# A change to a kernel

A Trainium2 kernel in Tile. Each change is traced through the code before it is run; then its result is given, and at the end why.

## The inputs

From the reference program:

~~~python
D_MODEL = 2048
BATCH = 1
SEQ = 512
DEPTH = 1
GDN_HEADS = 8
GDN_DK = 128
GDN_DV = 128
GDN_CONV = 4
GDN_CHUNK = 64
GDN_QK = GDN_HEADS * GDN_DK
GDN_V = GDN_HEADS * GDN_DV
GDN_CONV_CH = 2 * GDN_QK + GDN_V
SWA_HEADS = 16
SWA_KV_HEADS = 4
SWA_HEAD_DIM = 64
SWA_WINDOW = 128
SWA_BLOCK = 128
SWA_Q = SWA_HEADS * SWA_HEAD_DIM
SWA_KV = SWA_KV_HEADS * SWA_HEAD_DIM
REL_BUCKETS = 32
REL_MAX_DIST = 128
EPS = 1e-6
IN_SPLITS = (GDN_QK, GDN_QK, GDN_V, GDN_V, GDN_HEADS, GDN_HEADS,
             SWA_Q, SWA_KV, SWA_KV, SWA_Q, D_MODEL, D_MODEL)
IN_COLS = sum(IN_SPLITS)
kernel_name = "hybrid_gdn_swa_gated_merge_block"
_first_inputs = setup_inputs
_narrow_inputs = setup_inputs
~~~

The reference program's inputs, by name, type and shape:

~~~text
x: float32 [1, 512, 2048]
c: float32 [1, 2048]
w_ada: float32 [1, 2048, 6144]
b_ada: float32 [1, 6144]
norm_gain: float32 [1, 2048]
w_in: float32 [1, 2048, 10768]
conv_w: float32 [1, 4, 3072]
a_log: float32 [1, 8]
dt_bias: float32 [1, 8]
gdn_norm_gain: float32 [1, 128]
q_norm_gain: float32 [1, 64]
k_norm_gain: float32 [1, 64]
sinks: float32 [1, 16]
rel_bias: float32 [32, 16]
w_branch_gdn: float32 [1, 1024, 2048]
w_branch_swa: float32 [1, 1024, 2048]
w_out: float32 [1, 2048, 2048]
~~~

## The kernel

This version passes the check below. Parts that the changes do not touch are left out, as marked.

~~~python
from contextlib import ExitStack
import concourse.bass as bass
import concourse.tile as tile
from concourse import mybir
from concourse._compat import with_exitstack
F32 = mybir.dt.float32
F32R = mybir.dt.float32r
I32 = mybir.dt.int32
AF = mybir.ActivationFunctionType
ALU = mybir.AluOpType
AX = mybir.AxisListType
PSUM = bass.MemoryType.PSUM
DRAM = bass.MemoryType.DRAM
P = 128
T = 512
NT = T // P
D = 2048
KT = D // P
GH = 8
SH = 16
KVH = 4
HD = 64
EPS = 1e-6
QA, KA, VA, ZA, BA = 0, 1024, 2048, 3072, 4096
QB, KB, ZB, GLA, GLB = 4112, 5136, 5648, 6672, 8720
NEG = -1e30
NS4, NS2 = 22, 6
PXU = 6
NORM = {2: (0, 1), 3: (2, 3)}
LATE, EARLY, LAG = 44, 1, 2
WAIT, WAIT2, SOLVE = 3, 4, (1300.0, 1300.0)
POOL = ((0, 84),)
STAGES = ((0, 2), (2, 2), (4, 2), (6, 2), (8, 2), (10, 2), (12, 4))
ADA = ["VAVAVAVV", "AVAVAVVV", "AVAVAVAV"]
@with_exitstack
def tile_hybrid_block(
    ctx: ExitStack,
    tc: tile.TileContext,
    x, c, w_ada, b_ada, norm_gain, w_in, conv_w, a_log, dt_bias, gdn_norm_gain,
    q_norm_gain, k_norm_gain, sinks, rel_bias, w_branch_gdn, w_branch_swa, w_out,
    cst, out,
):
    nc = tc.nc
    V, S, G, TE, SY = nc.vector, nc.scalar, nc.gpsimd, nc.tensor, nc.sync
    x, out = x[0], out[0]
    w_ada, w_in, w_out = w_ada[0], w_in[0], w_out[0]
    w_bg, w_bs = w_branch_gdn[0], w_branch_swa[0]
    kp = ctx.enter_context(tc.tile_pool(name="kp", bufs=1))
    hp = ctx.enter_context(tc.tile_pool(name="hp", bufs=1))
    wp = ctx.enter_context(tc.tile_pool(name="wp", bufs=3))
    sp = ctx.enter_context(tc.tile_pool(name="sp", bufs=1))
    tp = ctx.enter_context(tc.tile_pool(name="tp", bufs=2))
    pa = ctx.enter_context(tc.tile_pool(name="pa", bufs=4, space=PSUM))
    pq = ctx.enter_context(tc.tile_pool(name="pq", bufs=4, space=PSUM))
    dp = ctx.enter_context(tc.tile_pool(name="dp", bufs=1, space=DRAM))
    ctx.enter_context(tc.manual_schedule())
    uid = [0]
    def nm(s):
        uid[0] += 1
        return f"{s}_{uid[0]}"
    def s4(name, dt=F32):
        return sp.tile([P, 1024], dt, tag="s4", name=nm(name), bufs=NS4)
    def s2(name, dt=F32):
        return sp.tile([P, 512], dt, tag="s2", name=nm(name), bufs=NS2)
    def hslot(q, w, name, dt=F32):
        return hp.tile([P, 4, 512], dt, tag=f"h{q}{('hi', 'lo')[w]}", name=nm(name))
    def small(name, n, bufs=2):
        return tp.tile([P, n], F32, tag=f"{name}", name=nm(name), bufs=bufs)
    def side(name):
        return pq.tile([P, 512], F32, tag="side", name=nm(name))
    def acc(name):
        return pa.tile([P, 512], F32, tag="acc", name=nm(name))
    def v3(t, a):
        return t.rearrange("p (a n) -> p a n", a=a)
    def flat(t):
        return t.rearrange("p a n -> p (a n)")
    def bc(t, n):
        return t.unsqueeze(len(t.shape)).broadcast_to([*t.shape, n])
    vecs = v3(s4("vecs")[:, 0:256], 2)
    V.memset(vecs, 0.0)
    cs = kp.tile([P, 640], F32, name="cs")
# ... lines 82 to 87 left out
    S.dma_start(cs[:, 128:640], cst[:, 128:640])
    ident = cs[:, 0:128]
    uincl = cs[:, 128:256]
    alow = cs[:, 256:384]
    ones = cs[:, 384:512]
    onehot = cs[0:32, 512:640]
    one = kp.tile([P, 1], F32, name="one")
    V.memset(one, 1.0)
    xt = [[None, None] for _ in range(NT)]
    for hf in range(2):
        for t in range(NT):
            if hf == 0:
                if t % 2 == 0:
                    x2 = v3(flat(hslot(2, t // 2, "x2")), 2)
                xx = x2[:, t % 2]
            else:
                xx = s4("x")
            SY.dma_start(xx, x[t * P:(t + 1) * P, hf * 1024:(hf + 1) * 1024])
            xt[t][hf] = xx
    xss = kp.tile([P, 2, NT], F32, name="xss")
    junk = s4("junk")
    def square(hf, t):
        S.activation(junk, xt[t][hf], AF.Square, accum_out=xss[:, hf, t:t + 1])
    for t in range(NT):
        square(0, t)
    rows = kp.tile([P, 32], F32, name="rows")
    relb = kp.tile([32, 16], F32, name="relb")
    gkrow = kp.tile([P, HD], F32, name="gkrow")
    krow = s2("krow")[:, 0:HD]
    wab = s4("wab")
    V.memset(wab[:, KT * 16:KT * 16 + 96], 0.0)
    def late_loads():
        SY.dma_start(rows[:, 0:8], a_log.broadcast_to([P, 8]))
        SY.dma_start(rows[:, 8:16], dt_bias.broadcast_to([P, 8]))
        SY.dma_start(rows[:, 16:32], sinks.broadcast_to([P, 16]))
        SY.dma_start(relb, rel_bias)
        SY.dma_start(gkrow, q_norm_gain.broadcast_to([P, HD]))
        SY.dma_start(krow, k_norm_gain.broadcast_to([P, HD]))
        SY.dma_start(v3(wab[:, 0:KT * 16], KT), w_in[:, BA:BA + 16].rearrange("(a p) n -> p a n", p=P))
    cols = kp.tile([P, 2, P], F32, name="cols")
    ps = side("ps_cols")
    for i in range(2):
        TE.transpose(ps[:, i * P:(i + 1) * P], vecs[:, i], ident)
    V.tensor_copy(flat(cols), ps[:, 0:256])
    gains = cols[:, 0, 16:32]
    cw = cols[:, 1]
    ghalf = kp.tile([P, 1], F32, name="ghalf")
    def sigmoid(o, xin, tmp):
        V.tensor_scalar(tmp, xin, -1.0, 87.0, op0=ALU.mult, op1=ALU.min)
        S.activation(tmp, tmp, AF.Exp)
        V.tensor_scalar(tmp, tmp, 1.0, None, op0=ALU.add)
        V.reciprocal(o, tmp)
    cc = kp.tile([P, 2, 16], F32, name="cc")
    sigmoid(cc[:, 0], cols[:, 0, 0:16], cc[:, 1])
    V.tensor_tensor(cc[:, 0], cc[:, 0], cols[:, 0, 0:16], op=ALU.mult)
    ccol = cc[:, 0]
    def rsqrt(o, xin, n, scale, eps):
        v = small("rs_v", n)
        t = small("rs_t", n)
        V.tensor_scalar(v, xin, float(scale), float(eps), op0=ALU.mult, op1=ALU.add)
        V.tensor_scalar(t.bitcast(I32), v.bitcast(I32), 1, None, op0=ALU.logical_shift_right)
        V.tensor_scalar(o.bitcast(I32), t.bitcast(I32), -1, 0x5F3759DF, op0=ALU.mult, op1=ALU.add)
        for _ in range(3):
            V.tensor_tensor(t, o, o, op=ALU.mult)
            V.scalar_tensor_tensor(t, t, -0.5, v, op0=ALU.mult, op1=ALU.mult)
            V.scalar_tensor_tensor(o, t, 1.5, o, op0=ALU.add, op1=ALU.mult)
    def split(hi, lo, src, E=V):
        S.copy(hi, src)
        E.tensor_tensor(lo, src, hi.bitcast(F32), op=ALU.subtract)
    def mm3(o, whi, wlo, mhi, mlo, start, stop):
        TE.matmul(o, lhsT=whi, rhs=mhi, start=start, stop=False)
        TE.matmul(o, lhsT=whi, rhs=mlo, start=False, stop=False)
        TE.matmul(o, lhsT=wlo, rhs=mhi, start=False, stop=stop)
    units, halves = [], []
    raws, casts = {}, {}
    lanes = []
    def unit(src, a):
        units.append((src, a))
        return len(units) - 1
    def half(u, view, mm, after=None):
        halves.append((u, view, mm, after))
    def before(s, f):
        u, view, mm, after = halves[s]
        def g(hi, lo):
            f()
            mm(hi, lo)
        halves[s] = (u, view, g, after)
    def by_rows(a, hf):
        return lambda raw: v3(raw, a)[:, hf * (a // 2):(hf + 1) * (a // 2)]
    def by_cols(a, hf):
        n = 512 // a
        return lambda raw: v3(raw, a)[:, :, hf * n:(hf + 1) * n]
    def w_dma(u):
        if u < len(units):
            src, a = units[u]
            raws[u] = wp.tile([P, 1024], F32, tag="wraw", name=nm("wraw"), bufs=3)
            SY.dma_start(v3(raws[u], a), src.rearrange("(a p) n -> p a n", p=P))
    def w_cast(s):
        if s < len(halves):
            u, view = halves[s][:2]
            hi = wp.tile([P, 512], F32R, tag="whi", name=nm("whi"), bufs=4)
            lo = wp.tile([P, 512], F32R, tag="wlo", name=nm("wlo"), bufs=4)
            src = view(raws[u])
            hi, lo = v3(hi, src.shape[1]), v3(lo, src.shape[1])
            split(hi, lo, src, G if any(a <= s < b for a, b in POOL) else V)
            casts[s] = (hi, lo)
    ndma = [0]
    def run(n):
        for _ in range(n):
            s = run.s
            run.s += 1
            while ndma[0] < len(units) and ndma[0] <= halves[min(s + 3, len(halves) - 1)][0] + 1:
                w_dma(ndma[0])
                ndma[0] += 1
            w_cast(s + 2)
            for l_ in list(lanes):
                if next(l_, l_) is l_:
                    lanes.remove(l_)
            u, hf, mm, after = halves[s]
            mm(*casts.pop(s))
            if after:
                after()
    run.s = 0
    cons, rel, hot = [], [], []
    def consumer():
        while True:
            while rel:
                rel.pop(0)()
            if hot:
                hot.pop(0)()
            if cons:
                cons.pop(0)()
            yield
    hhi, hlo = [None] * 4, [None] * 4
    AB = kp.tile([P, 2, KT], F32, name="AB")
    ada_v = w_ada.rearrange("(a p) (s n) -> p a s n", p=P, s=3)
    NP = 64
    wada = {}
    def ada_dma(p):
        if p >= NP:
            return
        j, u = divmod(p, 8)
        if p < 40 and u < 4:
            if u % 2 == 0:
                ada_dma.w2 = v3(flat(hslot(1 if j == 1 else 3, u // 2, "wada")), 2)
            w = ada_dma.w2[:, u % 2]
        else:
            w = s4("wada")
        w = w.rearrange("p (k s n) -> p k s n", k=2, s=2)
        for s_ in range(2):
            SY.dma_start(w[:, :, s_], ada_v[:, 2 * u:2 * u + 2, s_, 256 * j:256 * j + 256])
        wada[p] = w
    def ada_steps():
        for j in range(8):
            who = ADA[min(j, 2)]
            ps = side("ps_mod")
            acc_, px = {}, []
            def add(E, t, col):
                if E == "V":
                    if E in acc_:
                        V.scalar_tensor_tensor(acc_[E], t, col, acc_[E], op0=ALU.mult, op1=ALU.add)
                    else:
                        acc_[E] = v3(s2("accv"), 2)
                        V.tensor_scalar(acc_[E], t, col, None, op0=ALU.mult)
                else:
                    if E not in acc_:
                        acc_[E] = v3(s2("acca"), 2)
                        S.activation(acc_[E], t, AF.Copy, scale=col)
                    else:
                        S.activation(t, t, AF.Copy, scale=col)
                        G.tensor_tensor(acc_[E], acc_[E], t, op=ALU.add)
            for u in range(8):
                w = wada.pop(8 * j + u)
                for i in range(2):
                    add(who[u], w[:, i], ccol[:, 2 * u + i:2 * u + i + 1])
                if j == 0:
                    pass
                elif u > 3:
                    ada_dma(8 * j + u + 8)
                elif u % 2:
                    ada_dma(8 * j + u + 7)
                    ada_dma(8 * j + u + 8)
                if u == PXU:
                    for i in range(2):
                        k = 2 * j + i
                        px.append(side("ps_xT"))
                        hfk, kk = divmod(k * P, 1024)
                        for t in range(NT):
                            TE.transpose(px[i][:, t * P:(t + 1) * P], xt[t][hfk][:, kk:kk + P], ident)
                if j > 0 and u in NORM:
                    for t in NORM[u]:
                        normal(t, 256 * j, 256 * j + 256)
                yield
            sums = [acc_["A"], acc_["V"]] if j == 0 else [acc_["V"]]
            if j > 0:
                V.tensor_tensor(acc_["V"], acc_["V"], acc_["A"], op=ALU.add)
                for _ in range(LAG):
                    yield
            for n, a_ in enumerate(sums):
                for i in range(4):
                    col = 2 * i + n
                    TE.matmul(ps[:, col:col + 1], lhsT=flat(a_)[:, i * P:(i + 1) * P], rhs=one, start=True, stop=True)
            md = small("md", 4)
            V.tensor_reduce(md, ps[:, 0:8].rearrange("p (a n) -> p a n", n=2)[:, :, 0:len(sums)], axis=AX.X, op=ALU.add)
            ks = slice(2 * j, 2 * j + 2)
            V.tensor_tensor(AB[:, :, ks], v3(md, 2), cols[:, 0, 32:64].rearrange("p (w k) -> p w k", w=2)[:, :, ks],
                            op=ALU.add)
            V.scalar_tensor_tensor(AB[:, 1, ks], AB[:, 1, ks], 1.0, gains[:, ks], op0=ALU.add, op1=ALU.mult)
            q, r = divmod(2 * j, 4)
            if r == 0:
                hhi[q] = hslot(q, 0, "hhi", F32R)
                hlo[q] = hslot(q, 1, "hlo", F32R)
            for i in range(2):
                k = 2 * j + i
                a_, b_ = AB[:, 1, k:k + 1], AB[:, 0, k:k + 1]
                hf = s2("hf")
                S.activation(hhi[q][:, r + i], px[i], AF.Identity, scale=a_, bias=b_)
                V.tensor_scalar(hf, px[i], a_, b_, op0=ALU.mult, op1=ALU.add)
                V.tensor_tensor(hlo[q][:, r + i], hf, hhi[q][:, r + i].bitcast(F32), op=ALU.subtract)
            yield
    def th_tile():
        return tp.tile([P, T], F32, tag="th", name=nm("th"), bufs=2)
    def conv_steps(o, src, ct):
        st = {}
        def tap(s):
            wcol = (3 - s) * 24 + ct
            V.scalar_tensor_tensor(st["o"][:, s:], src[:, :T - s], cw[:, wcol:wcol + 1], st["o"][:, s:],
                                   op0=ALU.mult, op1=ALU.add)
        def a():
            st["o"] = o()
            S.activation(st["o"], src, AF.Copy, scale=cw[:, 3 * 24 + ct:3 * 24 + ct + 1])
            tap(1)
            tap(2)
        def b():
            tap(3)
            th = th_tile()
            S.activation(th, st["o"], AF.Tanh, scale=0.5)
            V.scalar_tensor_tensor(st["o"], th, 1.0, st["o"], op0=ALU.add, op1=ALU.mult)
        return [a, b]
    def silu2(o, src):
        th = th_tile()
        S.activation(th, src, AF.Tanh, scale=0.5)
        V.scalar_tensor_tensor(o, th, 1.0, src, op0=ALU.add, op1=ALU.mult)
    zd = dp.tile([4, P, 1024], F32, name="zd")
    oad = dp.tile([8, P, 1024], F32, name="oad")
    tgd = dp.tile([16, P, 1024], F32, name="tgd")
    class Group:
        def __init__(self, g):
            self.g = g
            self.kq, self.vT, self.zs = [None] * 4, [None] * 2, [None] * 2
            order = (KA, QA, ZA, VA)
            self.kinds = (0, 1, 3, 2)
            self.cols = [o + 512 * g + 256 * i for o in order for i in range(2)]
        def dst(self, kind, h):
            if kind == 2:
                if self.vT[h // 2] is None:
                    self.vT[h // 2] = v3(s4("vT"), 2)
                return self.vT[h // 2][:, h % 2]
            if self.kq[h] is None:
                self.kq[h] = v3(s4("kq"), 2)
            return self.kq[h][:, kind]
        def use(self, ci, m, src):
            h, kind = 2 * (ci % 2) + m, self.kinds[ci // 2]
            queue = hot if self.g else cons
            if kind == 3:
                def z():
                    if h % 2 == 0:
                        self.zs[h // 2] = v3(s4("zs"), 2)
                    silu2(self.zs[h // 2][:, h % 2], src)
                def put():
                    SY.dma_start(zd[2 * self.g + h // 2], flat(self.zs[h // 2]))
                queue.extend([z, put] if h % 2 else [z])
            else:
                queue.extend(conv_steps(lambda: self.dst(kind, h), src, self.cols[ci] // P + m))
    def plan_T(w, col, consume, nk=4, tiles=None):
        st = {}
        tiles = tiles or h_tile
        def mm(kq, hf):
            def f(hi, lo):
                if not st:
                    st["ac"] = [acc("acc") for _ in range(2)]
                for m in range(2):
                    ms = slice(m * P, (m + 1) * P)
                    for i in range(2):
                        k = kq * 4 + hf * 2 + i
                        mm3(st["ac"][m], hi[:, i, ms], lo[:, i, ms], *tiles(k), k == 0, k == 4 * nk - 1)
            return f
        def after():
            for m in range(2):
                consume(m, st["ac"][m])
        for kq in range(nk):
            u = unit(w[kq * 512:(kq + 1) * 512, col:col + 256], 4)
            for hf in range(2):
                half(u, by_rows(4, hf), mm(kq, hf), after if kq == nk - 1 and hf == 1 else None)
    def plan_tok(w, col, tile_of, consume, last=False):
        st = {}
        def mm(k):
            def f(hi, lo):
                if not st:
                    while hot:
                        hot.pop(0)()
                    st["ac"] = [acc("acct") for _ in range(NT)]
                st[k] = hi[:, 0], lo[:, 0]
                if last and k == KT - 2:
                    return
                for t in range(NT):
                    tsl = slice(t * P, (t + 1) * P)
                    for k_ in (k - 1, k) if last and k == KT - 1 else (k,):
                        wh, wl = st[k_]
                        sh, sl = (z[:, tsl] for z in tile_of(k_))
                        TE.matmul(st["ac"][t], lhsT=sh, rhs=wh, start=(k_ == 0), stop=False)
                        TE.matmul(st["ac"][t], lhsT=sh, rhs=wl, start=False, stop=False)
                        TE.matmul(st["ac"][t], lhsT=sl, rhs=wh, start=False, stop=(k_ == KT - 1))
                    if k == KT - 1:
                        consume(t, st["ac"][t])
            return f
# ... lines 404 to 407 left out
    def h_tile(k):
        q, r = divmod(k, 4)
        return hhi[q][:, r], hlo[q][:, r]
    g0, g1 = Group(0), Group(1)
    part = {}
    def plan_start():
        last = len(STAGES) - 1
        for si, (k0, nk) in enumerate(STAGES):
            for cp in range(0, 8, 2):
                st = {}
                def mm(ci, ks, st=st, k0=k0, nk=nk):
                    def f(hi, lo):
                        if ci not in st:
                            st[ci] = [acc("acc0") for _ in range(2)]
                        for m in range(2):
                            ms = slice(m * P, (m + 1) * P)
                            for i, k in enumerate(ks):
                                mh_, _ = h_tile(k)
                                TE.matmul(st[ci][m], lhsT=hi[:, i, ms], rhs=mh_, start=(k == k0), stop=False)
                                TE.matmul(st[ci][m], lhsT=lo[:, i, ms], rhs=mh_, start=False, stop=False)
                        for m in range(2):
                            ms = slice(m * P, (m + 1) * P)
                            for i, k in enumerate(ks):
                                _, ml_ = h_tile(k)
                                TE.matmul(st[ci][m], lhsT=hi[:, i, ms], rhs=ml_, start=False,
                                          stop=(k == k0 + nk - 1))
                    return f
                def after(ci, si=si, st=st):
                    def f():
                        def step():
                            if si == 0:
                                part[ci] = v3(s4("part"), 2)
                            for m in range(2):
                                if si == 0:
                                    S.copy(part[ci][:, m], st[ci][m])
                                else:
                                    V.tensor_tensor(part[ci][:, m], st[ci][m], part[ci][:, m], op=ALU.add)
                                if si == last:
                                    g0.use(ci, m, part[ci][:, m])
                        rel.append(step)
                    return f
                ks = slice(k0 * P, (k0 + nk) * P)
                if nk == 2:
                    u = unit(w_in[ks, g0.cols[cp]:g0.cols[cp] + 512], 2)
                    for i in range(2):
                        half(u, by_cols(2, i), mm(cp + i, (k0, k0 + 1)), after(cp + i))
                else:
                    us = [unit(w_in[ks, g0.cols[cp + i]:g0.cols[cp + i] + 256], 4) for i in range(2)]
                    for hf in range(2):
                        for i in range(2):
                            half(us[i], by_rows(4, hf), mm(cp + i, (k0 + 2 * hf, k0 + 2 * hf + 1)),
                                 after(cp + i) if hf else None)
    gv = kp.tile([P, 10, 32], F32, name="gv")
    beta, hbeta, gg, eG, ekd, egl = (gv[:, i] for i in range(6))
    t0, t1, t2, t3 = (gv[:, 6 + i] for i in range(4))
    alr = kp.tile([P, P], F32R, name="alr")
    def hc(t):
        return t.rearrange("p (h c) -> p h c", h=GH)
    def gdn_gates():
        nw = KT * 32
        wabr = s4("wabr", F32R)
        S.copy(wabr[:, nw:nw + 96], wab[:, KT * 16:KT * 16 + 96])
        wab3, wabr3 = v3(wab[:, 0:KT * 16], KT), v3(wabr[:, 0:nw], KT)
        S.copy(wabr3[:, :, 0:16], wab3)
        V.tensor_tensor(wabr3[:, :, 16:32], wab3, wabr3[:, :, 0:16].bitcast(F32), op=ALU.subtract)
        S.copy(alr, alow)
        S.activation(rows[:, 0:8], rows[:, 0:8], AF.Exp)
        yield
        psab = side("ps_ab")
        for k in range(KT):
            q, r = divmod(k, 4)
            ws = wabr[:, 32 * k:32 * k + P]
            TE.matmul(psab, lhsT=ws, rhs=hhi[q][:, r], start=(k == 0), stop=False)
# ... lines 481 to 489 left out
        ab = kp.tile([P, NT, 16], F32, name="ab")
# ... lines 491 to 500 left out
        S.activation(t2, t2, AF.Exp, scale=-1.0)
        V.tensor_scalar(t1, t1, 1.0, None, op0=ALU.add)
        V.reciprocal(beta, t1)
        V.tensor_scalar(hbeta, beta, 0.5, None, op0=ALU.mult)
        V.tensor_scalar(t1, t0, 0.0, None, op0=ALU.max)
        V.tensor_scalar(t3, t2, 2.0, None, op0=ALU.add)
        V.reciprocal(t3, t3)
        V.tensor_tensor(t2, t2, t3, op=ALU.mult)
        V.tensor_tensor(t3, t2, t2, op=ALU.mult)
# ... lines 510 to 514 left out
        V.tensor_tensor(t0, t0, t2, op=ALU.mult)
        V.tensor_tensor(t0, t0, t1, op=ALU.add)
# ... lines 517 to 529 left out
    def gdn_group(gr):
        g, kq, vT = gr.g, gr.kq, gr.vT
        hs = slice(16 * g, 16 * g + 16)
        def gs(t):
            return t[:, hs]
        def g3(t):
            return t.rearrange("p (h c) -> p h c", h=4)
        def decay(c_):
            ugt = s4("ug", F32R)
            ug = ugt.rearrange("p (w h n) -> p w h n", w=2, h=4)
            for w, t in ((0, t1), (1, t0)):
                G.tensor_tensor(ug[:, w], uincl.unsqueeze(1).broadcast_to([P, 4, P]),
                                bc(g3(gs(t))[:, :, c_], P), op=ALU.mult)
            return ugt
        def decay2(ugt):
            psd = side("ps_dec")
            for w in range(2):
                TE.matmul(psd, lhsT=alr, rhs=ugt[:, w * 512:(w + 1) * 512], start=(w == 0), stop=(w == 1))
            dec = s2("dec")
            S.activation(dec, psd, AF.Exp)
            d3 = v3(dec, 4)
            G.affine_select(d3, d3, pattern=[[0, 4], [1, P]], compare_op=ALU.is_ge, fill=0.0,
                            base=0, channel_multiplier=-1)
            return d3
        dec, ugs = {}, {}
        ss = small("ss", 32)
        junkp = tp.tile([P, P], F32, tag="junkp", name=nm("junkp"), bufs=1)
# ... lines 557 to 571 left out
        rr = tp.tile([P, 6, 16], F32, tag="rr", name=nm("rr"), bufs=2)
# ... lines 573 to 575 left out
        V.tensor_tensor(bk, gs(beta), rk, op=ALU.mult)
        V.scalar_tensor_tensor(nbe, bk, -1.0, gs(eG), op0=ALU.mult, op1=ALU.mult)
        V.tensor_tensor(kd, gs(ekd), rk, op=ALU.mult)
# ... lines 579 to 581 left out
        for c_ in range(NT + 1):
# ... lines 583 to 608 left out
        scr = dp.tile([2, 64, 1024], F32, name=nm("scr"))
# ... lines 610 to 621 left out
        for _ in range(WAIT):
            yield
        cost = 0.0
        for j in range(31):
            n, m = 31 - j, j + 1
            tmp = tp.tile([P, 256], F32, tag="slv", name=nm("slv"), bufs=1)
# ... lines 628 to 636 left out
        XN = s4("XN")
# ... lines 638 to 641 left out
        ZM = v3(s4("ZM"), 16)
# ... lines 643 to 645 left out
        for _ in range(WAIT2):
# ... lines 647 to 694 left out
        for c_ in range(NT):
# ... lines 696 to 718 left out
        for c_ in range(NT):
            cs_ = slice(c_ * P, (c_ + 1) * P)
            vn = v3(s2("vn"), 4)
            if c_ > 0:
                pk = side("ps_ks")
                R = v3(s2("R"), 4)
# ... lines 725 to 773 left out
        V.tensor_tensor(os_, os_, rq, op=ALU.mult)
        V.tensor_tensor(os_, os_, rq, op=ALU.mult)
        f = small("of", 16)
        rsqrt(f, os_, 16, 1.0 / P, EPS)
        V.tensor_tensor(f, f, rq, op=ALU.mult)
# ... lines 779 to 792 left out
    vecd = dp.tile([16, P, 384], F32, name="vecd")
    def swa_bias():
        vec = s4("vec")[0:16, 0:384]
        G.memset(vec, NEG)
        psv = side("ps_vec")
        TE.matmul(psv[0:16, 0:P], lhsT=relb, rhs=onehot, start=True, stop=True)
        S.copy(vec[:, 128:256], psv[0:16, 0:P])
        G.dma_start(vecd, vec.unsqueeze(1).broadcast_to([16, P, 384]))
        yield
    qtok = {}
    kvt = []
    sq = kp.tile([P, 20, NT], F32, name="sq")
    rs_ = kp.tile([P, 20, NT], F32, name="rs_")
# ... lines 806 to 809 left out
            def step():
                if ch == 2 and t % 2 == 0:
                    kvt.append(v3(s4("kvt"), 2))
                if ch < 2 and t % 2 == 0:
                    qtok[ch, t // 2] = v3(s4("qtok"), 2)
                S.copy((qtok[ch, t // 2] if ch < 2 else kvt[t // 2])[:, t % 2], a)
            def step2():
                a = (qtok[ch, t // 2] if ch < 2 else kvt[t // 2])[:, t % 2]
                j2 = th_tile()
                S.activation(j2[:, 0:n * HD], a[:, 0:n * HD], AF.Square)
                V.tensor_reduce(sq[:, ch * 8:ch * 8 + n, t], j2[:, 0:n * HD].rearrange("p (h d) -> p h d", d=HD),
                                axis=AX.X, op=ALU.add)
# ... lines 822 to 827 left out
        def turn_keys(kT_):
            for h in range(4):
                pt = side("ps_kT")
                for t in range(NT):
                    TE.transpose(pt[:, t * P:(t + 1) * P],
                                 kd_[t // 2][:, t % 2, h].rearrange("p w d -> p (w d)").bitcast(F32), ident)
                if h % 2 == 0:
                    kT_.append(v3(s4("kT", F32R), 2))
                S.copy(kT_[h // 2][:, h % 2], pt)
                if h % 2 == 1:
                    yield
        def k3(t):
            return kvt[t // 2][:, t % 2, 0:256].rearrange("p (h d) -> p h d", d=HD)
# ... lines 841 to 856 left out
    class Attn:
        def __init__(self, g):
            self.g = g
        def norm(self):
            g = self.g
            rsqrt(flat(rs_[:, 4 * g:4 * g + 4]), flat(sq[:, 4 * g:4 * g + 4]), 16, 1.0 / HD, EPS)
            self.qhl = [s4("qhl", F32R).rearrange("p (t h w d) -> p t h w d", t=2, h=4, w=2) for _ in range(2)]
        def prep(self, ts):
            g = self.g
            for t in ts:
                q3 = qtok[g // 2, t // 2][:, t % 2, (g % 2) * 256:(g % 2 + 1) * 256]
                q3 = q3.rearrange("p (h d) -> p h d", d=HD)
                V.tensor_tensor(q3, q3, bc(rs_[:, 4 * g:4 * g + 4, t], HD), op=ALU.mult)
                qv = self.qhl[t // 2][:, t % 2]
                S.copy(qv[:, :, 0], q3)
                V.tensor_tensor(qv[:, :, 1], q3, qv[:, :, 0].bitcast(F32), op=ALU.subtract)
        def load(self):
            self.bias = v3(s4("bias"), 4)
            SY.dma_start(self.bias, bass.AP(vecd.tensor, vecd.offset + (4 * self.g) * P * 384 + 127,
                                            [[383, P], [P * 384, 4], [1, 256]]))
        def turn_q(self, i):
            if i == 0:
                self.qT = []
            self.qT.append(v3(s4("qT", F32R), 2))
            for h in (2 * i, 2 * i + 1):
                pt = side("ps_qT")
                for t in range(NT):
                    TE.transpose(pt[:, t * P:(t + 1) * P],
                                 self.qhl[t // 2][:, t % 2, h].rearrange("p w d -> p (w d)").bitcast(F32), ident)
                S.copy(self.qT[i][:, h % 2], pt)
        def logits(self, n):
# ... lines 888 to 897 left out
            mx = tp.tile([P, 5, 4], F32, tag="mx", name=nm("mx"), bufs=4)
# ... lines 899 to 907 left out
        def soft(self, n, pe, mx):
            n0 = 128 if n == 0 else 0
            for h in range(4):
                S.activation(pe[:, h, n0:], pe[:, h, n0:], AF.Exp, bias=mx[:, 2, h:h + 1],
                             accum_out=mx[:, 3, h:h + 1])
            S.activation(mx[:, 4], mx[:, 4], AF.Exp)
        def turn(self, n, pe):
            pT = {}
            for kb in range(1 if n == 0 else 0, 2):
                pt = side("ps_pT")
                for h in range(4):
                    TE.transpose(pt[:, h * P:(h + 1) * P], pe[:, h, kb * P:(kb + 1) * P], ident)
                pT[kb] = s2("pT")
                if kb:
                    S.copy(pT[kb], pt)
                else:
                    V.tensor_copy(pT[kb], pt)
            return pT
# ... lines 926 to 941 left out
        def finish(self):
            ob = obT[self.g]
            for i in range(2):
                pt = side("ps_obT")
                for n in range(NT):
                    TE.transpose(pt[:, n * P:(n + 1) * P], self.osb[:, n, i * P:(i + 1) * P], ident)
                V.tensor_tensor(ob[:, i], pt, ob[:, i], op=ALU.mult)
        def store(self):
            SY.dma_start(oad[4 + self.g], flat(obT[self.g]))
    def swa_attend():
# ... lines 952 to 961 left out
        NI = 16
# ... lines 963 to 988 left out
    def plan_z(g):
        zsb = []
        def consume(m, a):
            def step():
                if m == 0:
                    zsb.append(v3(s4("zsb"), 2))
                silu2(zsb[0][:, m], a)
                if m == 1:
                    obT.append(zsb[0])
            hot.append(step)
        plan_T(w_in, ZB + 256 * g, consume)
    def plan_gl(ph, m2):
        st = {}
        def consume(m, a):
            def step():
                if m == 0:
                    st["t"] = v3(s4("tg"), 2)
                S.activation(st["t"][:, m], a, AF.Tanh, scale=0.5)
            def put():
                SY.dma_start(tgd[ph * 8 + m2], flat(st["t"]))
            hot.extend([step, put] if m else [step])
        plan_T(w_in, (GLB if ph else GLA) + 256 * m2, consume)
    opair = {}
    def load_branches():
        for i in range(8):
            o_ = s4("oT")
            SY.dma_start(o_, oad[i])
            yield
            yield
            h_, l_ = s4("oh", F32R), s4("ol", F32R)
            for hf in range(2):
                hs = slice(hf * 512, (hf + 1) * 512)
                split(h_[:, hs], l_[:, hs], o_[:, hs])
                yield
            opair[i] = (v3(h_, 2), v3(l_, 2))
# ... lines 1024 to 1026 left out
        def tiles(ph):
            def f(k):
                h_, l_ = opair[4 * ph + k // 2]
                return h_[:, k % 2], l_[:, k % 2]
            return f
        def load():
            both = v3(flat(hslot(3, m2 % 2, "tg")), 2) if m2 < 6 else None
            for ph in range(2):
                t = both[:, ph] if m2 < 6 else s4("tg")
                tg[ph] = v3(t, 2)
                G.dma_start(t, tgd[ph * 8 + m2])
        def consume(ph):
            def f(m, a):
                ac[ph, m] = a
                def step():
                    V.scalar_tensor_tensor(tg[ph][:, m], tg[ph][:, m], 1.0, a, op0=ALU.add, op1=ALU.mult)
                def merge():
                    V.tensor_tensor(tg[0][:, m], tg[0][:, m], tg[1][:, m], op=ALU.add)
                    q, r = divmod(2 * m2 + m, 4)
                    if r == 0:
                        mh[q] = hslot(q, 0, "mh", F32R)
                        ml[q] = hslot(q, 1, "ml", F32R)
                    split(mh[q][:, r], ml[q][:, r], tg[0][:, m])
                hot.extend([step, merge] if ph else [step])
            return f
        first = len(halves)
# ... lines 1053 to 1062 left out
            def load(ku):
                us[ku] = v3(s4("wgate"), 2)
                SY.dma_start(us[ku], w_ada[ku * 256:(ku + 1) * 256, 2 * D + ch * 512:2 * D + (ch + 1) * 512]
                             .rearrange("(a p) n -> p a n", p=P))
# ... lines 1067 to 1089 left out
    def m_tile(k):
        return mh[k // 4][:, k % 4], ml[k // 4][:, k % 4]
    def plan_out(ch):
        csl = slice(ch * 512, (ch + 1) * 512)
        xo = []
        def load():
            for i in range(2):
                xo.append(v3(s4("xo"), 2))
                SY.dma_start(xo[i], x[i * 256:(i + 1) * 256, csl].rearrange("(t p) n -> p t n", p=P))
        def fin(t, a):
            y = s4("y")[:, 0:512]
            def step():
                V.tensor_tensor(y, a, gates[ch], op=ALU.mult)
            def step2():
                E = G if ch == 3 and t < 2 else V
                E.tensor_tensor(y, y, xo[t // 2][:, t % 2], op=ALU.add)
                SY.dma_start(out[t * P:(t + 1) * P, csl], y)
            if ch == 3:
                step()
                step2()
            else:
                rel.append(step)
                cons.append(step2)
        first = len(halves)
        plan_tok(w_out, ch * 512, m_tile, fin, last=(ch == 3))
        before(first, load)
    plan_start()
    n_start = len(halves)
    for ci, col in enumerate(g1.cols):
        plan_T(w_in, col, lambda m, a, ci=ci: g1.use(ci, m, a))
    n_g1 = len(halves)
    for m2 in range(8):
        plan_gl(0, m2)
    n_gla = len(halves)
    for ch in (2, 0, 1):
        plan_swa(ch)
    n_swa = len(halves)
    for g in range(4):
        plan_z(g)
    for m2 in range(8):
        plan_gl(1, m2)
    n_glb = len(halves)
    for m2 in range(8):
        plan_y(m2)
    n_y = len(halves)
    for ch in range(4):
        plan_out(ch)
    for p in range(16):
        if p in (8, 11, 14):
            w_dma(ndma[0])
            ndma[0] += 1
        ada_dma(p)
    for t in range(NT):
        square(1, t)
    xs = small("xs", NT)
    xr = kp.tile([P, NT], F32, name="xr")
    ada = ada_steps()
    def normal(t, a, b):
        xx = xt[t][a // 1024][:, a % 1024:(b - 1) % 1024 + 1]
        S.activation(xx, xx, AF.Copy, scale=xr[:, t:t + 1])
    next(ada)
    V.tensor_tensor(xs, xss[:, 0], xss[:, 1], op=ALU.add)
    rsqrt(xr, xs, NT, 1.0 / D, EPS)
    next(ada)
    for t in range(NT):
        normal(t, 0, 256)
    V.tensor_scalar(ghalf, cols[:, 0, 80:81], 0.5, None, op0=ALU.mult)
    for _ in range(5):
        next(ada)
    next(ada)
    w_cast(0)
    w_cast(1)
    next(ada)
    lanes.append(consumer())
    def start_lane():
        need, t = [], 0
        for k0, nk in STAGES:
            need += [t] if nk == 2 else [t, t + 2]
            t += 4 * nk
        N = 9 + LAG
        done, t0 = N, run.s
        while done < 8 * N:
            t = run.s - t0 + 1
            want = max(N + (N * j) * (t / max(need[j] - EARLY, 1) if t < need[j] - EARLY else 1) for j in range(1, 8))
            while done < min(8 * N, want - 1e-6):
                next(ada)
                done += 1
            yield
    lanes.append(start_lane())
    run(LATE)
    late_loads()
    run(n_start - LATE)
    V.scalar_tensor_tensor(gkrow, gkrow, HD ** -0.5, krow, op0=ALU.mult, op1=ALU.mult)
    def gdn_all():
        yield from gdn_gates()
        while cons:
            yield
        yield from gdn_group(g0)
        while run.s < n_g1 + 5:
            yield
        yield from gdn_group(g1)
        yield from swa_bias()
        while run.s < n_swa + 2 or cons:
            yield
        yield from swa_attend()
        yield from load_branches()
    def keys_lane():
        while run.s < n_gla + 18 or cons:
            yield
        yield from swa_keys()
    def gate_lane():
        while run.s < n_glb + 2:
            yield
        yield from gate_all()
# ... lines 1204 to 1214 left out
_INS = ["x", "c", "w_ada", "b_ada", "norm_gain", "w_in", "conv_w", "a_log", "dt_bias", "gdn_norm_gain",
# ... lines 1216 to 1233 left out
def kernel(**inputs):
# ... lines 1235 to 1239 left out
    for name in _INS:
        a = np.ascontiguousarray(inputs[name])
        arrays[f"in_{name}_dram"] = a
        args.append(nc.dram_tensor(f"in_{name}_dram", a.shape, mybir.dt.from_np(a.dtype), kind="ExternalInput").ap())
    cst = _constants()
    arrays["in_cst_dram"] = cst
    args.append(nc.dram_tensor("in_cst_dram", cst.shape, F32, kind="ExternalInput").ap())
    args.append(nc.dram_tensor("out_0_dram", (1, T, D), F32, kind="ExternalOutput").ap())
# ... lines 1248 to 1252 left out
~~~

## The check

Each version is built for the chip and then run in the instruction-level simulator with its race detector on. The run must end, and the outputs must be finite and agree with the reference within bounds. A version can fail by a data race, a semaphore race, a deadlock, NaN or inf, wrong values, a read of memory that it has not written, or a refusal by the build. The simulator fills memory that was never written with NaN and refuses most reads of bytes that still belong to an earlier tile. Tile gives a tile its slot at its first write; tiles of one tag take their slots in the order in which the code first writes them, while other ready work may be reordered; a deadlock over slots is found when the kernel is built.

## Change 1, to the kernel above

~~~diff
--- before.py
+++ after.py
@@ -25,13 +25,10 @@
 QB, KB, ZB, GLA, GLB = 4112, 5136, 5648, 6672, 8720
 NEG = -1e30
 NS4, NS2 = 22, 6
-PXU = 6
-NORM = {2: (0, 1), 3: (2, 3)}
-LATE, EARLY, LAG = 44, 1, 2
+LATE = 44
 WAIT, WAIT2, SOLVE = 3, 4, (1300.0, 1300.0)
-POOL = ((0, 84),)
-STAGES = ((0, 2), (2, 2), (4, 2), (6, 2), (8, 2), (10, 2), (12, 4))
-ADA = ["VAVAVAVV", "AVAVAVVV", "AVAVAVAV"]
+STAGES = ((0, 2), (2, 2), (4, 4), (8, 4), (12, 4))
+PEROWS = (16, 8, 8, 4, 4)
 @with_exitstack
 def tile_hybrid_block(
     ctx: ExitStack,
@@ -96,12 +93,9 @@
     xt = [[None, None] for _ in range(NT)]
     for hf in range(2):
         for t in range(NT):
-            if hf == 0:
-                if t % 2 == 0:
-                    x2 = v3(flat(hslot(2, t // 2, "x2")), 2)
-                xx = x2[:, t % 2]
-            else:
-                xx = s4("x")
+            if t % 2 == 0:
+                x2 = v3(flat(hslot(1 + hf, t // 2, "x2")), 2)
+            xx = x2[:, t % 2]
             SY.dma_start(xx, x[t * P:(t + 1) * P, hf * 1024:(hf + 1) * 1024])
             xt[t][hf] = xx
     xss = kp.tile([P, 2, NT], F32, name="xss")
@@ -141,6 +135,9 @@
     sigmoid(cc[:, 0], cols[:, 0, 0:16], cc[:, 1])
     V.tensor_tensor(cc[:, 0], cc[:, 0], cols[:, 0, 0:16], op=ALU.mult)
     ccol = cc[:, 0]
+    cpad = v3(s2("cpad"), 16)
+    V.memset(cpad, 0.0)
+    V.tensor_copy(cpad[:, :, 0], ccol)
     def rsqrt(o, xin, n, scale, eps):
         v = small("rs_v", n)
         t = small("rs_t", n)
@@ -151,9 +148,9 @@
             V.tensor_tensor(t, o, o, op=ALU.mult)
             V.scalar_tensor_tensor(t, t, -0.5, v, op0=ALU.mult, op1=ALU.mult)
             V.scalar_tensor_tensor(o, t, 1.5, o, op0=ALU.add, op1=ALU.mult)
-    def split(hi, lo, src, E=V):
+    def split(hi, lo, src):
         S.copy(hi, src)
-        E.tensor_tensor(lo, src, hi.bitcast(F32), op=ALU.subtract)
+        V.tensor_tensor(lo, src, hi.bitcast(F32), op=ALU.subtract)
     def mm3(o, whi, wlo, mhi, mlo, start, stop):
         TE.matmul(o, lhsT=whi, rhs=mhi, start=start, stop=False)
         TE.matmul(o, lhsT=whi, rhs=mlo, start=False, stop=False)
@@ -189,7 +186,7 @@
             lo = wp.tile([P, 512], F32R, tag="wlo", name=nm("wlo"), bufs=4)
             src = view(raws[u])
             hi, lo = v3(hi, src.shape[1]), v3(lo, src.shape[1])
-            split(hi, lo, src, G if any(a <= s < b for a, b in POOL) else V)
+            split(hi, lo, src)
             casts[s] = (hi, lo)
     ndma = [0]
     def run(n):
@@ -221,90 +218,110 @@
     hhi, hlo = [None] * 4, [None] * 4
     AB = kp.tile([P, 2, KT], F32, name="AB")
     ada_v = w_ada.rearrange("(a p) (s n) -> p a s n", p=P, s=3)
-    NP = 64
+    homes = {}
+    pieces = []
+    for g_, (k0_, nk_) in enumerate(STAGES):
+        per = 4 // nk_
+        pieces += [(g_, r_, per) for r_ in range(0, KT, per)]
+    HOMES = [c_ for h_ in "3s" "s3" "12s3" "23s3" "s3s3" for c_ in 4 * h_]
     wada = {}
-    def ada_dma(p):
-        if p >= NP:
-            return
-        j, u = divmod(p, 8)
-        if p < 40 and u < 4:
-            if u % 2 == 0:
-                ada_dma.w2 = v3(flat(hslot(1 if j == 1 else 3, u // 2, "wada")), 2)
-            w = ada_dma.w2[:, u % 2]
+    nada = [0]
+    def ada_dma(n=1):
+        for _ in range(n):
+            p = nada[0]
+            if p >= len(pieces):
+                return
+            nada[0] += 1
+            g, r, per = pieces[p]
+            if HOMES[p] == "s":
+                w = s4("wada")
+            else:
+                if p % 2 == 0:
+                    ada_dma.w2 = v3(flat(hslot(int(HOMES[p]), p // 2 % 2, "wada")), 2)
+                w = ada_dma.w2[:, p % 2]
+            k0, nk = STAGES[g]
+            c0, n_ = k0 * P, nk * P
+            if per == 1:
+                SY.dma_start(v3(w, 2), ada_v[:, r, 0:2, c0:c0 + n_])
+            else:
+                w4 = w.rearrange("p (k s n) -> p k s n", k=per, s=2)
+                for s_ in range(2):
+                    SY.dma_start(w4[:, :, s_], ada_v[:, r:r + per, s_, c0:c0 + n_])
+            for i in range(per):
+                wada[g, r + i] = w[:, i * (1024 // per):(i + 1) * (1024 // per)]
+    xnT = {}
+    def turn_x(k, E):
+        if k % 2 == 0:
+            xnT[k // 2] = v3(s4("xnT"), 2)
+        pt = side("ps_xT")
+        hfk, kk = divmod(k * P, 1024)
+        for t in range(NT):
+            TE.transpose(pt[:, t * P:(t + 1) * P], xt[t][hfk][:, kk:kk + P], ident)
+        if E is S:
+            S.copy(xnT[k // 2][:, k % 2], pt)
         else:
-            w = s4("wada")
-        w = w.rearrange("p (k s n) -> p k s n", k=2, s=2)
-        for s_ in range(2):
-            SY.dma_start(w[:, :, s_], ada_v[:, 2 * u:2 * u + 2, s_, 256 * j:256 * j + 256])
-        wada[p] = w
-    def ada_steps():
-        for j in range(8):
-            who = ADA[min(j, 2)]
-            ps = side("ps_mod")
-            acc_, px = {}, []
-            def add(E, t, col):
-                if E == "V":
-                    if E in acc_:
-                        V.scalar_tensor_tensor(acc_[E], t, col, acc_[E], op0=ALU.mult, op1=ALU.add)
-                    else:
-                        acc_[E] = v3(s2("accv"), 2)
-                        V.tensor_scalar(acc_[E], t, col, None, op0=ALU.mult)
+            V.tensor_copy(xnT[k // 2][:, k % 2], pt)
+    def ada_group(g, ahead):
+        k0, nk = STAGES[g]
+        nb = nk // 2
+        first = [p_[0] for p_ in pieces].index(g)
+        rows_ = [side("ps_row") for _ in range(nb)]
+        npe = PEROWS[g]
+        av = None
+        for q4 in range(4):
+            for half_ in range(2):
+                rs = range(4 * q4 + 2 * half_, 4 * q4 + 2 * half_ + 2)
+                if 4 * q4 < npe:
+                    if half_ == 1:
+                        for b_ in range(nb):
+                            for r in range(4 * q4, 4 * q4 + 4):
+                                j = r % 4
+                                TE.matmul(rows_[b_][32 * j:32 * j + 32], lhsT=cpad[:, r],
+                                          rhs=wada[g, r][:, b_ * 512:b_ * 512 + 512],
+                                          start=(q4 == 0), stop=(4 * q4 + 4 == npe))
+                        for r in range(4 * q4, 4 * q4 + 4):
+                            del wada[g, r]
                 else:
-                    if E not in acc_:
-                        acc_[E] = v3(s2("acca"), 2)
-                        S.activation(acc_[E], t, AF.Copy, scale=col)
-                    else:
-                        S.activation(t, t, AF.Copy, scale=col)
-                        G.tensor_tensor(acc_[E], acc_[E], t, op=ALU.add)
-            for u in range(8):
-                w = wada.pop(8 * j + u)
-                for i in range(2):
-                    add(who[u], w[:, i], ccol[:, 2 * u + i:2 * u + i + 1])
-                if j == 0:
-                    pass
-                elif u > 3:
-                    ada_dma(8 * j + u + 8)
-                elif u % 2:
-                    ada_dma(8 * j + u + 7)
-                    ada_dma(8 * j + u + 8)
-                if u == PXU:
-                    for i in range(2):
-                        k = 2 * j + i
-                        px.append(side("ps_xT"))
-                        hfk, kk = divmod(k * P, 1024)
-                        for t in range(NT):
-                            TE.transpose(px[i][:, t * P:(t + 1) * P], xt[t][hfk][:, kk:kk + P], ident)
-                if j > 0 and u in NORM:
-                    for t in NORM[u]:
-                        normal(t, 256 * j, 256 * j + 256)
-                yield
-            sums = [acc_["A"], acc_["V"]] if j == 0 else [acc_["V"]]
-            if j > 0:
-                V.tensor_tensor(acc_["V"], acc_["V"], acc_["A"], op=ALU.add)
-                for _ in range(LAG):
-                    yield
-            for n, a_ in enumerate(sums):
-                for i in range(4):
-                    col = 2 * i + n
-                    TE.matmul(ps[:, col:col + 1], lhsT=flat(a_)[:, i * P:(i + 1) * P], rhs=one, start=True, stop=True)
-            md = small("md", 4)
-            V.tensor_reduce(md, ps[:, 0:8].rearrange("p (a n) -> p a n", n=2)[:, :, 0:len(sums)], axis=AX.X, op=ALU.add)
-            ks = slice(2 * j, 2 * j + 2)
-            V.tensor_tensor(AB[:, :, ks], v3(md, 2), cols[:, 0, 32:64].rearrange("p (w k) -> p w k", w=2)[:, :, ks],
-                            op=ALU.add)
-            V.scalar_tensor_tensor(AB[:, 1, ks], AB[:, 1, ks], 1.0, gains[:, ks], op0=ALU.add, op1=ALU.mult)
-            q, r = divmod(2 * j, 4)
-            if r == 0:
-                hhi[q] = hslot(q, 0, "hhi", F32R)
-                hlo[q] = hslot(q, 1, "hlo", F32R)
-            for i in range(2):
-                k = 2 * j + i
-                a_, b_ = AB[:, 1, k:k + 1], AB[:, 0, k:k + 1]
-                hf = s2("hf")
-                S.activation(hhi[q][:, r + i], px[i], AF.Identity, scale=a_, bias=b_)
-                V.tensor_scalar(hf, px[i], a_, b_, op0=ALU.mult, op1=ALU.add)
-                V.tensor_tensor(hlo[q][:, r + i], hf, hhi[q][:, r + i].bitcast(F32), op=ALU.subtract)
-            yield
+                    for r in rs:
+                        w = wada.pop((g, r))
+                        col = ccol[:, r:r + 1]
+                        if av is None:
+                            av = s4("accv")[:, 0:512 * nb]
+                            V.tensor_scalar(av, w, col, None, op0=ALU.mult)
+                        else:
+                            V.scalar_tensor_tensor(av, w, col, av, op0=ALU.mult, op1=ALU.add)
+                used = first + (8 * q4 + 4 * half_ + 4) // (8 // nk)
+                ada_dma(used + ahead - nada[0])
+                yield
+        sums = s4("asum")[:, 0:512 * nb] if av is None else av
+        for b_ in range(nb):
+            bs = slice(b_ * 512, b_ * 512 + 512)
+            if av is None:
+                S.copy(sums[:, bs], rows_[b_])
+            else:
+                V.tensor_tensor(sums[:, bs], rows_[b_], av[:, bs], op=ALU.add)
+        yield
+        ps = side("ps_mod")
+        for i in range(2 * nk):
+            TE.matmul(ps[:, i:i + 1], lhsT=sums[:, i * P:(i + 1) * P], rhs=one, start=True, stop=True)
+        ks = slice(k0, k0 + nk)
+        V.tensor_tensor(AB[:, :, ks], v3(ps[:, 0:2 * nk], 2),
+                        cols[:, 0, 32:64].rearrange("p (w k) -> p w k", w=2)[:, :, ks], op=ALU.add)
+        V.scalar_tensor_tensor(AB[:, 1, ks], AB[:, 1, ks], 1.0, gains[:, ks], op0=ALU.add, op1=ALU.mult)
+        q, r0 = divmod(k0, 4)
+        if r0 == 0:
+            hhi[q] = hslot(q, 0, "hhi", F32R)
+            hlo[q] = hslot(q, 1, "hlo", F32R)
+        for i in range(nk):
+            k, r = k0 + i, r0 + i
+            a_, b_ = AB[:, 1, k:k + 1], AB[:, 0, k:k + 1]
+            src = xnT[k // 2][:, k % 2]
+            hf = s2("hf")
+            S.activation(hhi[q][:, r], src, AF.Identity, scale=a_, bias=b_)
+            S.activation(hf, src, AF.Identity, scale=a_, bias=b_)
+            V.tensor_tensor(hlo[q][:, r], hf, hhi[q][:, r].bitcast(F32), op=ALU.subtract)
+            if i % 2:
+                yield
     def th_tile():
         return tp.tile([P, T], F32, tag="th", name=nm("th"), bufs=2)
     def conv_steps(o, src, ct):
@@ -452,10 +469,10 @@
                     for i in range(2):
                         half(u, by_cols(2, i), mm(cp + i, (k0, k0 + 1)), after(cp + i))
                 else:
-                    us = [unit(w_in[ks, g0.cols[cp + i]:g0.cols[cp + i] + 256], 4) for i in range(2)]
-                    for hf in range(2):
-                        for i in range(2):
-                            half(us[i], by_rows(4, hf), mm(cp + i, (k0 + 2 * hf, k0 + 2 * hf + 1)),
+                    for i in range(2):
+                        u = unit(w_in[ks, g0.cols[cp + i]:g0.cols[cp + i] + 256], 4)
+                        for hf in range(2):
+                            half(u, by_rows(4, hf), mm(cp + i, (k0 + 2 * hf, k0 + 2 * hf + 1)),
                                  after(cp + i) if hf else None)
     gv = kp.tile([P, 10, 32], F32, name="gv")
     beta, hbeta, gg, eG, ekd, egl = (gv[:, i] for i in range(6))
@@ -1134,47 +1151,51 @@
     n_y = len(halves)
     for ch in range(4):
         plan_out(ch)
-    for p in range(16):
-        if p in (8, 11, 14):
-            w_dma(ndma[0])
-            ndma[0] += 1
-        ada_dma(p)
+    ada_dma(6)
+    w_dma(0)
+    ada_dma(2)
+    w_dma(1)
+    ndma[0] = 2
+    ada_dma(4)
     for t in range(NT):
         square(1, t)
     xs = small("xs", NT)
     xr = kp.tile([P, NT], F32, name="xr")
-    ada = ada_steps()
-    def normal(t, a, b):
-        xx = xt[t][a // 1024][:, a % 1024:(b - 1) % 1024 + 1]
-        S.activation(xx, xx, AF.Copy, scale=xr[:, t:t + 1])
-    next(ada)
     V.tensor_tensor(xs, xss[:, 0], xss[:, 1], op=ALU.add)
     rsqrt(xr, xs, NT, 1.0 / D, EPS)
+    for hf in range(2):
+        for t in range(NT):
+            V.tensor_scalar(xt[t][hf], xt[t][hf], xr[:, t:t + 1], None, op0=ALU.mult)
+    V.tensor_scalar(ghalf, cols[:, 0, 80:81], 0.5, None, op0=ALU.mult)
+    ada = ada_group(0, -8)
+    for _ in range(4):
+        next(ada)
+    for k in range(4):
+        turn_x(k, (S, V)[k % 2])
     next(ada)
-    for t in range(NT):
-        normal(t, 0, 256)
-    V.tensor_scalar(ghalf, cols[:, 0, 80:81], 0.5, None, op0=ALU.mult)
-    for _ in range(5):
-        next(ada)
     next(ada)
+    for k in range(4, 8):
+        turn_x(k, (S, V)[k % 2])
     w_cast(0)
     w_cast(1)
-    next(ada)
+    for _ in range(4):
+        next(ada)
     lanes.append(consumer())
     def start_lane():
-        need, t = [], 0
-        for k0, nk in STAGES:
-            need += [t] if nk == 2 else [t, t + 2]
-            t += 4 * nk
-        N = 9 + LAG
-        done, t0 = N, run.s
-        while done < 8 * N:
-            t = run.s - t0 + 1
-            want = max(N + (N * j) * (t / max(need[j] - EARLY, 1) if t < need[j] - EARLY else 1) for j in range(1, 8))
-            while done < min(8 * N, want - 1e-6):
-                next(ada)
-                done += 1
-            yield
+        s = 0
+        for g in range(1, len(STAGES)):
+            n = 4 * STAGES[g - 1][1]
+            steps = ada_group(g, 8)
+            total = 9 + STAGES[g][1] // 2
+            done = 0
+            for i in range(n):
+                want = total if i == n - 1 else total * (i + 1) // n
+                while done < want:
+                    next(steps)
+                    done += 1
+                if g == 1:
+                    turn_x(8 + i, S)
+                yield
     lanes.append(start_lane())
     run(LATE)
     late_loads()
~~~

### Trace

1. Hunks in order.
 - Constants: `PXU`, `NORM`, `EARLY`, `LAG`, `POOL`, `ADA` go. `STAGES` becomes five stages, and `PEROWS = (16, 8, 8, 4, 4)` is new.
 - `x` now lives wholly in the `hslot` tags h1 (columns 0–1023) and h2 (1024–2047).
 - New `cpad` takes one `s2` slot, viewed [128,16,32].
 - `split` loses its engine argument, so the weight casts subtract on V.
 - `ada_dma`, `turn_x` and `ada_group` replace `ada_steps`. They touch tags h1–h3, `s4` and `side`.
 - `plan_start`, nk == 4: halves run unit by unit.
 - Startup and `start_lane` are rewritten.

2. Piece counts. `per = 4 // nk` is 2 for the two nk=2 stages (8 pieces each) and 1 for the three nk=4 stages (16 each), which totals 64. `HOMES` has 2+2+4+4+4 = 16 letters times 4, also 64. A per=2 piece is (k=2, s=2, n=256) = 1024 words, so each `wada[g, r]` is 512 wide. A per=1 piece is (2, 512), so it is 1024 wide. With `nb = nk // 2` both equal 512·nb, as `av` and the matmul slices require.

3. Is the row-packed matmul correct? `lhsT=cpad[:, r]` is [128,32] with c in column 0 and zeros elsewhere, written by `V.memset` and then `V.tensor_copy`. Output `rows_[b_][32*j:32*j+32]` starts at partition 0, 32, 64 or 96, which the Trainium skill's TensorE page gives as the column-tile starts. Each j issues `start=(q4 == 0)`, so four groups are open in one bank. The skill's PSUM page says `first_mm` clears the bank only on the 32-partition quadrants written, and each j owns one quadrant. All 128 rows get written, zeros included. The groups share one row tile (K=128), so the different-row-tile hazard does not arise. For npe=16, j=1 sums r=1,5,9,13; for npe=4 each group starts and stops at q4=0.

4. Is the reduction right? `sums` is the copied rows (npe=16) or rows plus `av`, the V products of rows npe..15. `lhsT=sums[:, i*P:(i+1)*P], rhs=one` adds over partitions, so column i is s·nk + k. `v3(ps[:, 0:2 * nk], 2)` then matches `(w k)` of `cols`. V reads one PSUM operand in each of these instructions. The values agree with the removed arithmetic.

5. Step counts. `ada_group` yields 8, then 1, then nk/2 times. Group 0: 4+1+1+4 = 10 `next` calls, equal to 8+1+1. `start_lane` uses `total = 9 + nk // 2`: 10, 11, 11, 11, reached at `i == n - 1`. Stage g−1 has 4·nk halves, so n = 8, 8, 16, 16, and the lane runs before that half's `mm`. Group g is therefore written before stage g's first `h_tile`.

6. h-slots, first trips. Startup loads pieces 0–11: 0–3 in h3, 4–11 in `s4`. In group 0, `ahead=-8` makes every `ada_dma` range empty. In group 1 the first step asks `9 + 8 - 12 = 5`, pieces 12–16. Pieces 12–15 reuse h3 after group 0's matmuls. Piece 16 takes h1, whose `x` was last read by `turn_x(0..7)`, already issued.

7. Is h2 free for piece 20? `want = 10*(i+1)//8` gives 1,2,3,5,6,7,8,10. The fifth step, at i=3, has used = 13, so nada reaches 21 and piece 20 is issued there. `turn_x(8+i)` for 11..15 follows in code order and still reads h2. The new tile must thus wait for `x` to be released by `turn_x(15)` at i=7. The bytes are safe, since a tile gets its slot only after release; the question becomes a cycle.

8. Following that wait: the stalled instruction is an SY DMA. At run s=3 the weight loop runs before the lanes and loads up to `halves[6][0] + 1` = unit 4. Before `turn_x(15)`, the PE needs halves 3–6 (units 1–3) and S/V need casts up to half 9 (unit 4). All were issued on SY earlier. Group 1's pieces 8–15 also precede piece 20. Unit 5, issued at s=5 behind the stall, is first cast at s=8. Between i=3 and i=7 the new `s4`, `s2` and `side` tiles have no SY writer. So nothing feeding `turn_x(15)` stands behind piece 20: SY idles, then continues. Ready work on the other engines may pass the blocked write, so no cycle appears in the printed lines. Piece 22 (h2 lo) closes the same way.

9. h-slots, middle and last.
 - Group 2: pieces 28,29 replace 12,13, finished. At q4=2 pieces 32,33 replace 20,21, which are rows 4,5 multiplied at q4=1. At q4=3 half 0 pieces 36,37 replace 28,29, rows 12,13 just popped.
 - Group 3: 44,45 replace 36,37 in the step that consumed rows 4,5, and 52,53 replace 44,45 after rows 12,13.
 - Group 4: 60,61 replace 52,53 after rows 4,5.
 - `hhi[1]`, `hhi[2]` and `hhi[3]` follow the last readers of pieces 16–19, 32–35 and 60–63.

10. `s4` occupancy, limit 22. Startup: `junk`, `wab`, eight pieces = 10. Stage 0 end: `wab` 1, `xnT[1..7]` 7, `part` 7, `accv` 1 = 16. Stage 1: 1 + 6 + 8 + 1 + pieces 24–27 = 20. Stage 3: 1 + 2 + 8 + 1 + at most 8 = 20. It does not reach 22 in these stages. In the last stage `kq`, `vT` and `zs` add 8 to 8 parts and `wab`, giving 17.

11. `s2` and PSUM. `cpad` holds one of six `s2` slots until group 4's matmuls. `krow` joins at `late_loads`, and each `hf` is transient. `side` holds at most two rows plus `ps_xT` or `ps_mod`, of four. `acc`: an nk=4 column block now keeps two tiles for two halves, and `consumer` drains them in the next step before `mm`.

12. Weight pipeline. Two consecutive halves per unit: at s=1 units 1, 2, 3 are live, exactly `bufs=3`, with unit 0 cast. `w_dma(0)`, `w_dma(1)` and `ndma[0] = 2` agree.

13. Normalization. Squares read `xt` first; then `V.tensor_scalar(xt[t][hf], ...)` scales all eight halves before any `turn_x`. `hf` and `hhi` come from the same Identity with the same scale and bias, so `hlo` is the true residue. `AB` is added, then scaled by `gains`, as formerly.

14. Names. The shown callers of `split` pass three arguments. `plan_tok`, `plan_y`, `gate_all` and others are partly left out, so a use of a removed name there cannot be judged.

15. Weighing. No certain fault was found. The riskiest new access is piece 20's DMA into h2 ahead of `turn_x(11..15)`. It is closed by the slot wait and by unit 4 being loaded at the head of run step 3, so the transposes can proceed. The residual risk is a build that refuses this out-of-order slot demand. The forecast is that the version passes.

Verdict before the run: it passes the check (chance of passing: 72 in 100).

### Result

The version passed the check. It also gave the right result on a Trainium2 chip.

## Why change 1 passed

A near version deadlocked:

~~~text
DeadlockException: Deadlock detected!
Tile xnT_104_523 (needed by I-529, InstTensorCopy from kernel.py::267) is waiting for a slot of tag 's4' of pool 'sp' (bufs=22); all of that tag's slots are held by accv_79_422, part_102_516, part_63_350, part_69_382, part_78_414, part_86_451, part_95_485, wab_10_116, wada_103_521, wada_80_425, wada_87_456, wada_96_490, x_4_98, x_5_100, x_6_102, x_7_104, xnT_30_230, xnT_33_247, xnT_36_260, xnT_56_323, xnT_71_387, xnT_88_458.
Tile wraw_126_615 (needed by I-616, InstDMACopy from kernel.py::184) is waiting for a slot of tag 'wraw' of pool 'wp' (bufs=3); all of that tag's slots are held by wraw_108_544, wraw_75_408, wraw_92_479.
[cut]
~~~

From that version to this one:

~~~diff
--- before.py
+++ after.py
@@ -94,10 +94,7 @@
     for hf in range(2):
         for t in range(NT):
-            if hf == 0:
-                if t % 2 == 0:
-                    x2 = v3(flat(hslot(2, t // 2, "x2")), 2)
-                xx = x2[:, t % 2]
-            else:
-                xx = s4("x")
+            if t % 2 == 0:
+                x2 = v3(flat(hslot(1 + hf, t // 2, "x2")), 2)
+            xx = x2[:, t % 2]
             SY.dma_start(xx, x[t * P:(t + 1) * P, hf * 1024:(hf + 1) * 1024])
             xt[t][hf] = xx
@@ -227,8 +224,5 @@
         per = 4 // nk_
         pieces += [(g_, r_, per) for r_ in range(0, KT, per)]
-    HOMES = ["3", "3", "3", "3", "1", "1", "1", "1"] + ["s"] * 4 + ["3"] * 4
-    HOMES += ["1"] * 4 + ["s"] * 4 + ["2"] * 4 + ["3"] * 4
-    HOMES += ["s"] * 4 + ["3"] * 4 + ["s"] * 4 + ["3"] * 4
-    HOMES += ["s"] * 4 + ["3"] * 4 + ["s"] * 4 + ["3"] * 4
+    HOMES = [c_ for h_ in "3s" "s3" "12s3" "23s3" "s3s3" for c_ in 4 * h_]
     wada = {}
     nada = [0]
~~~

The easiest break was the tag `s4` with its 22 slots, in group 1, while `turn_x(8 + i, S)` makes xnT tiles that must outlive several stages.

The near version kept the second half of `x` in `s4`, and its `HOMES` put pieces 20–23 there too. The message lists 22 holders: accv 1, parts 6, `wab` 1, `wada` 4, `x` 4, xnT 6. By the code the waiting xnT is `xnT[7]`, for k=14, at i=6; `xnT[0]` is already free. The `x` tiles are released only after `turn_x(15)`, which stands behind it. The pieces wait for group 2, `accv` for group 1's tenth step, whose matmuls read it last, the parts for the last stage. None can be freed first. The `wraw` wait is likely downstream.

Here `hslot(1 + hf, ...)` takes `x` out of `s4`, and `"12s3"` sends pieces 20–23 to h2. At i=6 the tag holds 1 + 6 + 1 + 6 = 14, so the new xnT is the 15th. Which edit alone would suffice: not run.

The deciding rule, from the message and the task's statement of Tile: a tile needs a free slot at its first write, and a cycle of such waits is refused at build.

The trace in hindsight. Step 10 decided it: its 16 and 20 recount correctly, against 22 slots. It leaves out stage 2, which in code order peaks at 18 (`wab` 1, xnT 4, parts 8, `accv` 1, pieces 4). Step 1's list of tags is incomplete: `ada_group` also writes h0 (`hhi[0]`, `hlo[0]`) and `s2` (`hf`). No other false step was found. Step 15 ranks piece 20's wait in h2 as riskiest; that wait is real and harmless, but the near version broke on `s4`. The pass settles the doubt about "this out-of-order slot demand". Step 14 rested on left-out lines, and the built kernel shows that no removed name is missed.

To carry over. When a change moves long-lived tiles between pool tags, count the tag's holders at each new first write, and, where no slot is free, check that some holder can be freed first.
